# A change to a kernel

A Trainium2 kernel in raw Bass. Each change is traced through the code before it is run; then its result is given, and at the end why.

## The inputs

From the reference program:

~~~python
D_MODEL = 1024
BATCH = 1
SEQ = 512
DEPTH = 2
HEAD_DIM = 64
A_HEADS = 8
A_KV_HEADS = 2
B_HEADS = 8
B_KV_HEADS = 2
IDX_HEADS = 8
IDX_DIM = 64
WINDOW = 128
BLOCK = 128
TOPK_MAX = 256
ROPE_THETA = 10000.0
D_FF = ((-(-8 * D_MODEL // 3)) + 255) // 256 * 256
ALPHA = (2.0 * DEPTH) ** 0.25
BETA = (8.0 * DEPTH) ** -0.25
A_Q = A_HEADS * HEAD_DIM
A_KV = A_KV_HEADS * HEAD_DIM
B_Q = B_HEADS * HEAD_DIM
B_KV = B_KV_HEADS * HEAD_DIM
I_Q = IDX_HEADS * IDX_DIM
I_K = IDX_DIM
I_W = IDX_HEADS
_PIECES = [A_Q, A_KV, A_KV, B_Q, B_KV, B_KV, I_Q, I_K]
SPLITS = [int(v) for v in np.cumsum(_PIECES)]
D_IN = SPLITS[-1] + I_W
kernel_name = "hybrid_swa_sink_dsa_deepnorm_adaln"
_drawn_inputs = setup_inputs
def setup_inputs(seed: int = 0) -> dict:
    key = jax.random.key(seed)
    ks = jax.random.split(key, 20)
    f32 = jnp.float32
    nrm = lambda k, shape, s: jax.random.normal(k, shape, f32) * s
    x = nrm(ks[0], (BATCH, SEQ, D_MODEL), 1.0)
    c = nrm(ks[1], (BATCH, D_MODEL), 1.0)
    offset = jax.random.randint(ks[2], (BATCH, 1), 0, 1024, dtype=jnp.int32)
    positions = offset + jnp.arange(SEQ, dtype=jnp.int32)[None, :]
    w_ada = nrm(ks[3], (DEPTH, D_MODEL, 6 * D_MODEL), 0.5 * D_MODEL ** -0.5)
    b_ada = nrm(ks[4], (DEPTH, 6 * D_MODEL), 0.01)
    col_scale = np.ones((D_IN,), np.float32)
    col_scale[SPLITS[1]:SPLITS[2]] = BETA
    col_scale[SPLITS[4]:SPLITS[5]] = BETA
    w_in = nrm(ks[5], (DEPTH, D_MODEL, D_IN), D_MODEL ** -0.5) * jnp.asarray(col_scale)
    attn_sinks = nrm(ks[6], (DEPTH, A_HEADS), 1.0)
    g_a = 1.0 + nrm(ks[7], (DEPTH, A_Q), 0.02)
    g_b = 1.0 + nrm(ks[8], (DEPTH, B_Q), 0.02)
    w_o = nrm(ks[9], (DEPTH, A_Q + B_Q, D_MODEL), BETA * (A_Q + B_Q) ** -0.5)
    ln1_g = 1.0 + nrm(ks[10], (DEPTH, D_MODEL), 0.02)
    ln1_b = nrm(ks[11], (DEPTH, D_MODEL), 0.02)
    w_gate = nrm(ks[12], (DEPTH, D_MODEL, D_FF), D_MODEL ** -0.5)
    w_up = nrm(ks[13], (DEPTH, D_MODEL, D_FF), D_MODEL ** -0.5)
    w_down = nrm(ks[14], (DEPTH, D_FF, D_MODEL), BETA * D_FF ** -0.5)
    ln2_g = 1.0 + nrm(ks[15], (DEPTH, D_MODEL), 0.02)
    ln2_b = nrm(ks[16], (DEPTH, D_MODEL), 0.02)
    return {"x": x, "c": c, "positions": positions, "w_ada": w_ada, "b_ada": b_ada,
            "w_in": w_in, "attn_sinks": attn_sinks, "g_a": g_a, "g_b": g_b, "w_o": w_o,
            "ln1_g": ln1_g, "ln1_b": ln1_b, "w_gate": w_gate, "w_up": w_up, "w_down": w_down,
            "ln2_g": ln2_g, "ln2_b": ln2_b}
def setup_inputs(seed=0):
    import zlib
    import numpy as np
    out = dict(_drawn_inputs(seed))
    spreads = {}
    factors = {'attn_sinks': 4.013, 'g_a': 6.032, 'g_b': 5.72}
    for name, (base, spread) in spreads.items():
        noise = np.random.default_rng([zlib.crc32(name.encode()), seed]).standard_normal(out[name].shape)
        drawn = base * np.exp(spread * noise) if base else spread * noise
        out[name] = __import__('jax').numpy.asarray(drawn.astype(out[name].dtype))
    for name, factor in factors.items():
        out[name] = (out[name] * factor).astype(out[name].dtype)
    return out
~~~

## The kernel

This version passes the check below. Parts that the changes do not touch are left out, as marked.

~~~python
from contextlib import ExitStack
import numpy as np
import concourse.bass as bass
from concourse import mybir
F32 = mybir.dt.float32
F32R = mybir.dt.float32r
I32 = mybir.dt.int32
ALU = mybir.AluOpType
ACT = mybir.ActivationFunctionType
P = 128
D_MODEL, SEQ, DEPTH = 1024, 512, 2
HD = 64
HEADS = 8
KV_HEADS = 2
PAIRS = HEADS // KV_HEADS
TOPK = min(256, SEQ // 4)
# ... lines 17 to 20 left out
T = SEQ // P
KD = D_MODEL // P
# ... lines 23 to 25 left out
PW = 1024
CW = (512, 328, 512, 256, 512)
CK = (2, 2, 2, 4, 2)
CP = tuple(KD // k for k in CK)
C0P = tuple(sum(CP[:c]) for c in range(5))
WO_P = sum(CP)
GU_P = (WO_P + 8, WO_P + 8 + 2 * FG[0] + FG[0])
DN_P = (GU_P[0] + 2 * FG[0], GU_P[1] + 2 * FG[1])
NP = DN_P[1] + FG[1]
RING = 4
assert NP % RING == 0 and NP == 92 and D_MODEL == 1024 and SEQ == 512
PHASES = [(C0P[c], CP[c]) for c in range(5)] + [(WO_P, 4), (WO_P + 4, 4)]
# ... lines 38 to 40 left out
BANKS = {0: 0, 1: 4, 2: 0, 3: 0, WO0: 0, WO1: 4, DN00: 0, DN01: 4, DN10: 4, DN11: 0}
GU_BANK = (4, 0)
UNITS = [("A", t) for t in range(T)] + [("B", 0), ("B", 1), ("B", 3), ("B", 2)]
IDX_TILES = (3, 2, 1)
# ... lines 45 to 47 left out
P_RING = 4
QB_BANK = 5
QB_FREE = 40
PT_RING = 4
# ... lines 52 to 67 stand in the diff
CUT = -3.1e38
NEG = -1.0e38
# ... lines 70 to 73 left out
def build_trunk(nc, x, c_col, positions, inv_freq, weights, w_ada, b_ada, ln_col, ln_row, sinks, g_col, out):
    with ExitStack() as ctx:
        def sb(name, shape, dt=F32, on=ctx):
            return on.enter_context(nc.sbuf_tensor(name, shape, dt))
        def sem(name):
            return ctx.enter_context(nc.semaphore(name))
        bank = [ctx.enter_context(nc.psum_tensor(f"bank{i}", [P, 512], F32)) for i in range(8)]
        w_raw = sb("w_raw", [P, RING, PW])
        w_hi = sb("w_hi", [P, RING, PW], F32R)
        w_lo = sb("w_lo", [P, RING, PW], F32R)
        xs = sb("xs", [P, T, D_MODEL])
        hT_hi = sb("hT_hi", [P, KD, SEQ], F32R)
        hT_lo = sb("hT_lo", [P, KD, SEQ], F32R)
        scratch = sb("scratch", [P, PW])
        ada_w = sb("ada_w", [P, RING, PW])
        ada_acc = sb("ada_acc", [P, 2, PW])
        gt_row = sb("gt_row", [P, D_MODEL])
        g_row = sb("g_row", [P, D_MODEL])
        b_row = sb("b_row", [P, D_MODEL])
        ident = sb("ident", [P, P])
        ones = sb("ones", [P, P])
# ... lines 95 to 98 left out
        modb = sb("modb", [P, 6 * DEPTH, KD])
        mod = sb("mod", [P, 6 * DEPTH, KD])
# ... lines 101 to 116 left out
        with ExitStack() as att:
            pq = sb("pq", [P, 2, T, 512], on=att)
            pk = sb("pk", [P, T, 256], on=att)
            v_b = sb("v_b", [P, T, P + HD], on=att)
            v_a = sb("v_a", [P, T, P + HD], on=att)
            wi = sb("wi", [P, T, HEADS], on=att)
            qT = sb("qT", [P, 2, PAIRS, SEQ], on=att)
            kiT = sb("kiT", [P, SEQ], on=att)
# ... lines 125 to 131 stand in the diff
        with ExitStack() as ffn:
            gu_hi = sb("gu_hi", [P, FG[0], SEQ], F32R, on=ffn)
# ... lines 134 to 150 left out
        piece_used = sem("piece_used")
        tile_done = sem("tile_done")
# ... lines 153 to 158 left out
        proj_evac = sem("proj_evac")
# ... lines 160 to 162 left out
        roped = sem("roped")
        roped_dve = sem("roped_dve")
# ... lines 165 to 168 left out
        qk_transposed = sem("qk_transposed")
        qk_ready = sem("qk_ready")
        idx_scored = sem("idx_scored")
        relu_done = sem("relu_done")
        idx_acc = sem("idx_acc")
# ... lines 174 to 195 left out
        ada_used = sem("ada_used")
        mod_taken = sem("mod_taken")
        mod_reduced = sem("mod_reduced")
        gt_diag = sem("gt_diag")
        gt_spread = sem("gt_spread")
        gt_taken = sem("gt_taken")
# ... lines 202 to 212 left out
        def slot(l, p):
            return (l * NP + p) % RING
        def place(q, t):
            return WO0_ORDER.index(t) if q == WO0 else t
        def wait_phase(eng, l, q, t):
            if place(q, t) < T - 1:
                eng.wait_ge(tile_done, l * 33 + 3 * q + place(q, t) + 1)
            else:
                eng.wait_ge(piece_used, used(l, PHASES[q][0] + PHASES[q][1] - 1))
# ... lines 222 to 225 left out
        def at_tile(stage, t):
            return T * stage + t + 1
# ... lines 228 to 234 stand in the diff
            return 8 * l + u + 1
        def at_z(l, q, t):
            return 24 * l + 4 * (q - WO0) + t + 1
# ... lines 238 to 244 stand in the diff
            return bank[3 + n % 2] if n < QB_FREE else bank[(QB_BANK, 3, 4)[(n - QB_FREE) % 3]]
        def on_dve(u, h):
# ... lines 247 to 256 left out
            i = 8 * u + h - n
            return None if i < 0 else (i // 8, i % 8)
# ... lines 259 to 265 stand in the diff
            heads, (v, a, b) = rope_views(c, t)
            n = HD // 2
            def over_heads(table, d0, d1):
                return table[:, t, d0:d1].unsqueeze(1).to_broadcast([P, heads, d1 - d0])
            engine.tensor_tensor(b[:, :, 0:n], v[:, :, n:HD], over_heads(sin_t, 0, n), ALU.mult)
# ... lines 271 to 297 left out
        def _(pool):
            fetched = [2 * KD]
            def ada_fetch(upto):
                while fetched[0] < upto:
                    n = fetched[0]
                    if n >= RING:
                        pool.wait_ge(ada_used, n - RING + 1)
                    pool.dma_start(ada_w[:, n % RING, :], w_ada[n // KD, n % KD]).then_inc(ada_in[n % RING], 16)
                    fetched[0] += 1
# ... lines 307 to 311 left out
            def rope(l, c, t):
                pool.wait_ge(proj_evac, at_chunk(l, c, t))
                if at_roped(l, c, t) > 1:
                    pool.wait_ge(roped, at_roped(l, c, t) - 1)
                rotate(nc.gpsimd, c, t).then_inc(rotated, 1)
                pool.wait_ge(rotated, at_roped(l, c, t))
                rotate_sum(nc.gpsimd, c, t).then_inc(roped, 1)
# ... lines 319 to 350 left out
            nc.gpsimd.memset(ones[:], 1.0).then_inc(consts, 1)
# ... lines 352 to 358 left out
            for l in range(DEPTH):
# ... lines 360 to 362 left out
                for t in range(T):
                    rope(l, 0, t)
                    if l == 0:
                        ada_fetch(3 * KD + t + 1)
                pool.wait_ge(roped, at_roped(l, 0, T - 1))
                for g in range(KV_HEADS):
                    other = slice((1 - g) * HD, (2 - g) * HD)
# ... lines 370 to 380 stand in the diff
                        rsqrt(l, (i - LAG_ROOT) // 8)
                    if i in AFFINE_AT and l > 0:
                        affine(2 * l, AFFINE_AT.index(i))
                    if i in GAIN_AT:
                        gain(l, GAIN_AT.index(i))
# ... lines 386 to 403 left out
        def _(pe):
            nc.tensor.sem_inc(piece_used, RING)
            def wait_piece(l, p):
                pe.wait_ge(hi_ready, converted(l, p))
                pe.wait_ge(lo_ready, converted(l, p))
            def split_product(dst, a_hi, a_lo, b_hi, b_lo, first, last):
                pe.matmul(dst, a_hi, b_hi, start=first, stop=False)
                pe.matmul(dst, a_hi, b_lo, start=False, stop=False)
                return pe.matmul(dst, a_lo, b_hi, start=False, stop=last)
            def transpose_x(stage, t, b0):
# ... lines 414 to 420 left out
                    pe.wait_ge(h_scaled_act, at_tile(stage, t - 2))
                for k in range(KD):
                    m = pe.transpose(bank[b0 + 2 * (t % 2) + k // 4][:, (k % 4) * P:(k % 4 + 1) * P],
                                     xs[:, t, k * P:(k + 1) * P], ident[:])
                m.then_inc(x_transposed, 1)
            def reduce_mod(g, b):
                if g == 0:
                    pe.wait_ge(consts, 4)
                pe.wait_ge(ada_used, (g + 1) * KD)
                for k in range(KD):
                    m = pe.matmul(bank[b][:, k:k + 1], ada_acc[:, g % 2, k * P:(k + 1) * P], ones[:, 0:1],
                                  start=True, stop=True)
                m.then_inc(mod_reduced, 1)
            def spread_gate(l, which, b):
                pe.wait_ge(gt_diag, 2 * l + which + 1)
                for half in range(2):
                    m = pe.matmul(bank[b + half][:], ones[:], scratch[:, half * 512:(half + 1) * 512],
                                  start=True, stop=True)
                m.then_inc(gt_spread, 1)
            def accumulate(l, q, j0, j1, a_hi, a_lo, nk, width, wait_tile):
                p0, n = PHASES[q]
                for j in range(j0, j1):
                    wait_piece(l, p0 + j)
                    s = slot(l, p0 + j)
                    for t in range(T):
                        if j == 0:
                            wait_tile(t)
                        rows = slice(t * P, (t + 1) * P)
# ... lines 449 to 458 left out
            def finish_tile(l, q, t, a_hi, a_lo, wait_tile):
                p0, n = PHASES[q]
                rows = slice(t * P, (t + 1) * P)
# ... lines 462 to 476 left out
            def project_first(l):
                p0, n = PHASES[0]
                for pair in range(2):
                    for j in range(n):
# ... lines 481 to 483 left out
                        for t in (2 * pair, 2 * pair + 1):
# ... lines 485 to 488 left out
                            rows = slice(t * P, (t + 1) * P)
# ... lines 490 to 494 left out
                            if t == T - 1:
                                m.then_inc(piece_used, 1)
                            elif j == n - 1:
                                m.then_inc(tile_done, 1)
                        if pair == 0 and j == 1:
                            transpose_x(2 * l, T - 1, 4)
            def project(l, c, j0, j1):
                def wait_tile(t):
                    if c == 1:
                        pe.wait_ge(h_scaled_dve, scaled_dve(2 * l, T - 1))
                        pe.wait_ge(h_scaled_act, at_tile(2 * l, T - 1))
# ... lines 506 to 511 stand in the diff
                    pe.wait_ge(yT_hi, at_unit(l, n))
                    pe.wait_ge(yT_lo, at_unit(l, n))
                elif kind == "qb":
# ... lines 515 to 545 stand in the diff
                n = 8 * u + h
                if n < 2:
                    pe.wait_ge(qk_ready, at_chunk(l, 3, T - 1))
                    pe.wait_ge(proj_evac, at_chunk(l, 3, T - 1))
                else:
                    pe.wait_ge(masked, at_head(l, u, h) - (2 if n < QB_FREE else 3))
                if n == QB_FREE:
                    pe.wait_ge(proj_evac, at_chunk(l, 4, T - 1))
                if kind == "B" and h == 0:
                    pe.wait_ge(qk_ready, at_chunk(l, 4, t))
# ... lines 556 to 558 left out
                pe.matmul(s_bank(n)[:, 0:hi - lo], qT[:, a, h // 2, t * P:(t + 1) * P],
                          kT[:, a, h % 2, lo:hi], start=True, stop=True).then_inc(scored, 1)
# ... lines 561 to 568 stand in the diff
                for b in range((hi - lo) // P):
                    m = pe.transpose(bank[6 + h % 2][:, b * P:(b + 1) * P],
                                     prob[:, n % P_RING, b * P:(b + 1) * P], ident[:])
                m.then_inc(p_transposed, 1)
            def head_values(l, u, h):
# ... lines 574 to 576 left out
                if h == 0:
                    if u >= 2:
                        pe.wait_ge(y_ready, at_unit(l, u - 2))
                    else:
                        pe.wait_ge(proj_evac, at_chunk(l, 3, T - 1))
# ... lines 582 to 595 left out
            def project_qb(l, t, j):
                p = PHASES[4][0] + j
                if t == 0:
                    wait_piece(l, p)
                if j == 0 and t > 0:
                    pe.wait_ge(proj_evac, at_chunk(l, 4, t - 1))
                rows = slice(t * P, (t + 1) * P)
                s = slot(l, p)
                for kk in range(CK[4]):
                    k = j * CK[4] + kk
                    cols = slice(kk * CW[4], (kk + 1) * CW[4])
                    m = split_product(bank[QB_BANK][:], hT_hi[:, k, rows], hT_lo[:, k, rows],
                                      w_hi[:, s, cols], w_lo[:, s, cols], k == 0, k == KD - 1)
                if t == T - 1:
                    m.then_inc(piece_used, 1)
                elif j == CP[4] - 1:
                    m.then_inc(tile_done, 1)
            def out_first(l, t):
                p0, n = PHASES[WO0]
# ... lines 615 to 619 left out
                rows = slice(t * P, (t + 1) * P)
                for j in range(n):
# ... lines 622 to 629 left out
                    if t == WO0_ORDER[-1]:
                        m.then_inc(piece_used, 1)
                if t != WO0_ORDER[-1]:
                    m.then_inc(tile_done, 1)
            def attention(l):
                in_bank2 = ("chunk", 3)
                for i in range(64 + LAG_Y):
# ... lines 637 to 640 left out
                    if i in QB_STEPS:
                        project_qb(l, QB_STEPS.index(i) // CP[4], QB_STEPS.index(i) % CP[4])
                    if 0 <= i - LAG_V < 64:
                        head_values(l, (i - LAG_V) // 8, (i - LAG_V) % 8)
# ... lines 645 to 651 stand in the diff
                        in_bank2 = ("y", (i - LAG_Y) // 8)
            def gate_up(l, g):
                s0 = slot(l, GU_P[g])
# ... lines 655 to 694 left out
            def down(l, g, half):
                q = DN00 + 2 * g + half
                last = (g, half) == (1, 1)
                def wait_tile(t):
# ... lines 699 to 709 left out
                    elif q == DN10:
                        pe.wait_ge(z_done, at_z(l, DN01, t))
                        if t == T - 1:
                            pe.wait_ge(mod_taken, 6 * DEPTH)
# ... lines 714 to 718 left out
                if not last:
                    accumulate(l, q, 2 if q == DN00 else 0, PHASES[q][1], gu_hi, gu_lo, 2, 512, wait_tile)
                    return
                accumulate(l, q, 0, PHASES[q][1] - 4, gu_hi, gu_lo, 2, 512, wait_tile)
# ... lines 723 to 726 left out
            reduce_mod(0, 0)
            reduce_mod(1, 1)
            for t in range(T - 1):
                transpose_x(0, t, 4)
# ... lines 731 to 762 stand in the diff
                wait_pT(pe, l, 7, 7)
# ... lines 764 to 769 stand in the diff
                    if t == 0:
                        pe.wait_ge(z_done, at_z(l, WO0, T - 1))
# ... lines 772 to 780 left out
        def _(act):
            conv = [0]
            def convert(l, upto):
                while conv[0] < min(l * NP + upto, DEPTH * NP):
                    p = conv[0]
                    if WO_P <= p % NP < WO_P + 8:
                        act.wait_ge(weight_gained, 8 * l + p % NP - WO_P + 1)
                    else:
                        act.wait_ge(raw_in[p % RING], 16 * (p // RING + 1))
                    act.wait_ge(piece_used, p + 1)
                    nc.scalar.activation(w_hi[:, p % RING, :], w_raw[:, p % RING, :], ACT.Copy).then_inc(hi_ready, 1)
                    conv[0] += 1
            def build_h(stage, t, b0, upto):
# ... lines 794 to 812 left out
                nc.scalar.activation(hT_hi[:, :, t * P:(t + 1) * P],
                                     scratch[:].rearrange("p (k s) -> p k s", k=KD), ACT.Copy).then_inc(h_hi, 1)
            def evacuate(l, c, t):
# ... lines 816 to 826 stand in the diff
                    if l > 0:
                        act.wait_ge(qk_transposed, at_chunk(l - 1, 3, t))
                    for d in range(2):
                        nc.scalar.activation(pk[:, t, d * HD:(d + 1) * HD], src[:, 0:HD], ACT.Copy)
                    nc.scalar.activation(pk[:, t, P:2 * P], src[:, HD:HD + P], ACT.Copy)
                    nc.scalar.activation(v_b[:, t, 0:P], src[:, HD + P:HD + 2 * P], ACT.Copy)
                    nc.scalar.activation(v_b[:, t, P:P + HD], src[:, HD + P:2 * HD + P], ACT.Copy)
                    nc.scalar.activation(wi[:, t, :], src[:, HD + 2 * P:HD + 2 * P + HEADS], ACT.Copy,
                                         scale=HEADS ** -0.5 * HD ** -0.5).then_inc(proj_evac, 1)
                else:
                    act.wait_ge(qk_transposed, at_chunk(l, 1, t))
# ... lines 838 to 871 stand in the diff
                act.wait_ge(masked, at_head(l, u, h))
                p = prob[:, n % P_RING, 0:hi - lo]
                nc.scalar.activation(p, p, ACT.Exp, scale=-1.0, bias=nmax[:, u % 2, h:h + 1],
                                     accum_out=rowsum[:, u % 2, h:h + 1]).then_inc(probs, 1)
            def copy_p(l, u, h):
                lo, hi = keys_of(UNITS[u])
                act.wait_ge(p_transposed, at_head(l, u, h))
                if before := back(u, h, PT_RING):
                    act.wait_ge(av_done, at_head(l, *before))
# ... lines 881 to 895 left out
            def split_y(l, u):
# ... lines 897 to 899 left out
                nc.scalar.activation(hT_hi[:, k0:k0 + 4, t * P:(t + 1) * P],
                                     bank[2][:].rearrange("p (k s) -> p k s", k=4), ACT.Copy).then_inc(yT_hi, 1)
            def attention(l):
                for i in range(64 + LAG_SPLIT):
# ... lines 904 to 912 left out
                    if i - 1 in QB_STEPS[CP[4] - 1::CP[4]]:
                        evacuate(l, 4, QB_STEPS.index(i - 1) // CP[4])
                    for lag, part in ((LAG_NORM, square_y), (LAG_SCALE, scale_y), (LAG_SPLIT, split_y)):
# ... lines 916 to 922 stand in the diff
                p0 = GU_P[g]
                f0 = gu_before(l, g)
                s0 = slot(l, p0)
                with act.Fori(0, FG[g] // 2) as i:
                    for f in range(2):
                        act.wait_ge(piece_used, i * 4 + used(l, p0 + 2 * f))
                        nc.scalar.activation(silu_g[:, f, :], bank[GU_BANK[g] + 2 * f][:], ACT.Silu)\
                            .then_inc(gate_read, 1)
                        for j in (2 * f + 4, 2 * f + 5):
                            s = (s0 + j) % RING
                            act.wait_ge(raw_in[s], i * 16 + 16 * ((l * NP + p0 + j) // RING + 1))
                            act.wait_ge(piece_used, i * 4 + (l * NP + p0 + j + 1))
                            nc.scalar.activation(w_hi[:, s, :], w_raw[:, s, :], ACT.Copy).then_inc(hi_ready, 1)
# ... lines 936 to 942 left out
            for dst, src in ((modb[:], b_ada), (lnc[:], ln_col), (gcol[:], g_col)):
                act.dma_start(dst, src).then_inc(small_in, 16)
            act.dma_start(nsink[:], sinks.to_broadcast([P, DEPTH, HEADS])).then_inc(small_in, 16)
# ... lines 946 to 952 left out
            for l in range(DEPTH):
                for c in range(2):
# ... lines 955 to 980 stand in the diff
                for t in range(2):
                    build_h(2 * l + 1, t, 0, 0)
                convert(l, GU_P[0] + 3)
# ... lines 984 to 996 left out
        def _(dve):
# ... lines 998 to 1004 left out
            def convert(l, upto):
                while conv[0] < min(l * NP + upto, DEPTH * NP):
                    p = conv[0]
                    dve.wait_ge(hi_ready, p + 1)
                    if WO_P + 4 <= p % NP < WO_P + 8:
                        dve.wait_ge(weight_gained, 8 * l + p % NP - WO_P + 1)
                        dve.wait_ge(lo_ready, p)
                    nc.vector.tensor_tensor(w_lo[:, p % RING, :], w_raw[:, p % RING, :],
                                            w_hi[:, p % RING, :].bitcast(F32), ALU.subtract).then_inc(lo_ready, 1)
                    conv[0] += 1
            def ada_group(g, k0=0, k1=KD):
                for k in range(k0, k1):
                    n = g * KD + k
                    if k > 0:
                        dve.wait_ge(ada_used, n)
                    ada_piece(n, k, g)
            def ada_piece(n, k, g):
# ... lines 1022 to 1025 left out
                if k == 0:
                    if g >= 2:
                        dve.wait_ge(mod_reduced, g - 1)
                    nc.vector.tensor_scalar(ada_acc[:, g % 2, :], ada_w[:, n % RING, :], cc[:, 1, 0:1], None,
                                            ALU.mult).then_inc(ada_used, 1)
                else:
                    nc.vector.scalar_tensor_tensor(out=ada_acc[:, g % 2, :], in0=ada_w[:, n % RING, :],
                                                   scalar=cc[:, 1, k:k + 1], in1=ada_acc[:, g % 2, :],
                                                   op0=ALU.mult, op1=ALU.add).then_inc(ada_used, 1)
            def take_mod(g, b):
                dve.wait_ge(mod_reduced, g + 1)
                nc.vector.tensor_tensor(mod[:, g, :], bank[b][:, 0:KD], modb[:, g, :], ALU.add)\
                    .then_inc(mod_taken, 1)
                dve.wait_ge(mod_taken, g + 1)
            def h_coefficients(stage):
                l, second = stage // 2, stage % 2
                sh, sc = mod[:, 6 * l + 3 * second, :], mod[:, 6 * l + 3 * second + 1, :]
                nc.vector.scalar_tensor_tensor(out=hcoef[:, stage, 0, :], in0=sc, scalar=1.0,
                                               in1=lnc[:, stage, 0, :], op0=ALU.add, op1=ALU.mult)
# ... lines 1045 to 1049 left out
            def gate_diagonal(l, which):
                g = 6 * l + (GT1, GT2)[which]
                if which == 0:
                    dve.wait_ge(roped, at_roped(l, 4, T - 1))
# ... lines 1054 to 1077 left out
            def split_h(stage, t):
                dve.wait_ge(h_hi, at_tile(stage, t))
                cols = slice(t * P, (t + 1) * P)
                nc.vector.tensor_tensor(hT_lo[:, :, cols], scratch[:].rearrange("p (k s) -> p k s", k=KD),
                                        hT_hi[:, :, cols].bitcast(F32), ALU.subtract).then_inc(h_lo, 1)
            def rope(l, c, t):
                dve.wait_ge(proj_evac, at_chunk(l, c, t))
                if at_roped(l, c, t) > 1:
                    dve.wait_ge(roped_dve, at_roped(l, c, t) - 1)
                step(rotate(nc.vector, c, t))
                rotate_sum(nc.vector, c, t).then_inc(roped_dve, 1)
            def add_index_head(l, i, h):
                t = IDX_TILES[i]
# ... lines 1091 to 1097 stand in the diff
                    nc.vector.tensor_scalar(sc, part, weight, None, ALU.mult).then_inc(idx_acc, 1)
                else:
                    nc.vector.scalar_tensor_tensor(out=sc, in0=part, scalar=weight, in1=sc, op0=ALU.mult, op1=ALU.add)\
                        .then_inc(idx_acc, 1)
                dve.wait_ge(idx_acc, n + 1)
                if h == HEADS - 1:
                    own = scores[:, SC_AT[t] + t * P:SC_AT[t] + w]
                    step(nc.vector.tensor_tensor(own, own, band[:, P:2 * P], ALU.add))
                    top_step[t] = steps[0]
# ... lines 1107 to 1119 left out
            def top_rounds(r0, r1):
                for r in range(r0, r1):
                    for t in IDX_TILES:
                        top_max(t)
                    for t in IDX_TILES:
                        top_replace(t)
# ... lines 1126 to 1188 left out
            def residual(l, q, t, first):
                half = (q - WO0) % 2
# ... lines 1191 to 1297 left out
            def attention(l):
                for i in range(64 + LAG_SPLIT):
# ... lines 1300 to 1313 left out
                            copy_p(l, u, h)
                    for lag, part in ((LAG_NORM, norm_y), (LAG_ROOT, ask_root), (LAG_SPLIT, split_y)):
# ... lines 1316 to 1322 stand in the diff
                f0 = gu_before(l, g)
                s0 = slot(l, p0)
                with_ada = (l, g) == (0, 0)
                def low_half(i, j):
                    s = (s0 + j) % RING
                    dve.wait_ge(hi_ready, i * 4 + converted(l, p0 + j))
# ... lines 1329 to 1383 left out
            for l in range(DEPTH):
# ... lines 1385 to 1390 left out
                if l == 0:
                    ada_group(3, 0, 2)
                convert(l, C0P[2] + 2)
                if l == 0:
# ... lines 1395 to 1423 stand in the diff
                convert(l, WO_P + 6)
                for t in WO0_ORDER[:2]:
                    residual(l, WO0, t, True)
                    convert(l, WO_P + 7 + WO0_ORDER.index(t))
# ... lines 1428 to 1435 stand in the diff
                last_tiles(l, WO1, 0)
                feed(l, 0)
# ... lines 1438 to 1482 left out
    for half in range(2):
        cols = slice(half * HALF, (half + 1) * HALF)
# ... lines 1485 to 1504 left out
def kernel(x, c, positions, w_ada, b_ada, w_in, attn_sinks, g_a, g_b, w_o,
# ... lines 1506 to 1515 left out
    rows = np.stack([np.stack([g, b]) for l in range(DEPTH)
                     for g, b in ((ln1_g[l], ln1_b[l]), (ln2_g[l], ln2_b[l]))])
    before = np.concatenate([np.stack([one, zero])[None], rows[:-1]])
# ... lines 1519 to 1541 left out
~~~

## The check

Each version is built for the chip and then run in the instruction-level simulator with its race detector on. The run must end, and the outputs must be finite and agree with the reference within bounds. A version can fail by a data race, a semaphore race, a deadlock, NaN or inf, wrong values, a read of memory that it has not written, or a refusal by the build. The simulator fills memory that was never written with NaN and refuses most reads of bytes that still belong to an earlier tile. The race detector takes semaphore waits and drains, with what follows from them, as order. Queue order serves between TensorE's matmuls and transposes, except in the row-tile case below; on another engine it does not order a compute instruction's write after an earlier compute instruction's read, whatever the distance. It also counts as data races, when nothing orders them, two engines on one PSUM bank and 32-partition quadrant, reads included; two matmuls from different row tiles of one tiling mode into one bank and quadrant; and two Pool instructions in which different Q7 cores both read or both write the same 16 partitions, the cores being counted from each operand's start partition. A wait on an engine's compute instruction covers its earlier compute instructions. Most reads of SBUF or PSUM bytes last written under another tensor's name are refused, padding included.

## Change 1, to the kernel above

~~~diff
--- before.py
+++ after.py
@@ -52,16 +52,18 @@
 DVE_HEADS = (3, 7)
 LAG_T, LAG_V = 3, 5
 LAG_NORM, LAG_ROOT, LAG_SCALE, LAG_Y, LAG_SPLIT = 6, 7, 8, 11, 12
-QB_STEPS = tuple(1 + 7 * n // 3 for n in range(T * CP[4]))
+QB_FRONT = 2
+QB_STEPS = (None,) * QB_FRONT + tuple(1 + 5 * n // 2 for n in range(T * CP[4] - QB_FRONT))
 ROPE_AT = tuple(QB_STEPS[CP[4] * t + CP[4] - 1] + 2 for t in range(T))
 QB_AT = tuple(r + 3 for r in ROPE_AT[:-1]) + (ROPE_AT[-1] + 7,)
-ASIDE_AT = tuple(range(42, 58, 2))
+ASIDE_AT = (12, 18, 24, 30, 42, 46, 50, 54, 64, 65, 66, 67)
+ASIDE_FROM = 3 * KD + 4
 WO_AT = (42, 47, 52, 57)
 GAIN_AT = (39, 44, 49, 54, 58, 60, 62, 64)
-AFFINE_AT = (0, 15, 23, 31)
-EARLY_ROUNDS = 3
-ROUND_TILES = {3 * n: (IDX_TILES if n < 6 else (3, 1)) for n in range(TOPK // 8 - EARLY_ROUNDS)}
-ROUND_TILES.update({41 + 2 * n: (2,) for n in range(TOPK // 8 - EARLY_ROUNDS - 6)})
+AFFINE_AT = (0, 8, 18, 28)
+EARLY_ROUNDS = 1
+ROUND_TILES = {5 * n // 2: (IDX_TILES if n < 4 else (3, 1)) for n in range(TOPK // 8 - EARLY_ROUNDS)}
+ROUND_TILES.update({42 + n: (2,) for n in range(TOPK // 8 - EARLY_ROUNDS - 4)})
 MASKS_AT = {37: (3, 1), 54: (2,)}
 SH1, SC1, GT1, SH2, SC2, GT2 = range(6)
 TAKEN = -3.3e38
@@ -125,7 +127,6 @@
             kT = sb("kT", [P, 2, KV_HEADS, SEQ], on=att)
             scores = sb("scores", [P, SC_W], on=att)
             pT = sb("pT", [P, PT_RING, 512], on=att)
-        rel = pq[:, 0]
         prob = pq[:, 1]
         y = gt_row[:].rearrange("p (b n) -> p b n", b=2)
         angles = pq[:, 1, 0:2]
@@ -228,7 +229,7 @@
         def at_chunk(l, c, t):
             return 20 * l + 4 * c + t + 1
         def at_roped(l, c, t):
-            return (8 * l + c + t + 1) if c in (0, 4) else (12 * l + 4 * (c - 1) + t + 1)
+            return (12 * l if c % 2 == 0 else 8 * l) + 4 * (c // 2) + t + 1
         def at_head(l, u, h):
             return 64 * l + 8 * u + h + 1
         def at_unit(l, u):
@@ -238,7 +239,9 @@
         def rs_index(l, r):
             return 16 * l + r
         def qk_bank(c, t):
-            return 2 if c == 4 else 4 + t
+            return {0: 4 + t, 2: (4, 6, 7, 4)[t], 4: 2}[c]
+        def index_bank(h):
+            return bank[4 + (h + 2) % 4]
         def gu_before(l, g):
             return l * FC + g * FG[0]
         def s_bank(n):
@@ -259,7 +262,7 @@
         def rope_views(c, t):
             heads = (8, 4, 8, 2, 8)[c]
             v = pk[:, t, 0:heads * HD] if c in (1, 3) else pq[:, (c // 2) % 2, t, :]
-            parts = scratch if c in (0, 4) else gt_row
+            parts = scratch if c % 2 == 0 else gt_row
             return heads, [a.rearrange("p (h d) -> p h d", h=heads)
                            for a in (v, parts[:, 0:heads * HD], parts[:, 512:512 + heads * HD])]
         def rotate(engine, c, t):
@@ -370,11 +373,13 @@
                     nc.gpsimd.memset(kT[other, :, g, :], 0.0).then_inc(keys_zeroed, 1)
                     pool.wait_ge(keys_zeroed, 2 * l + g + 1)
                 if l == 0:
-                    ada_fetch(4 * KD + RING)
+                    ada_fetch(ASIDE_FROM + RING)
                     pool.wait_ge(small_in, 16 * 6)
+                for t in range(T):
+                    rope(l, 2, t)
                 for i in range(64 + LAG_ROOT):
                     if i in ASIDE_AT and l == 0:
-                        ada_fetch(4 * KD + RING + ASIDE_AT.index(i) + 1)
+                        ada_fetch(ASIDE_FROM + RING + ASIDE_AT.index(i) + 1)
                     if i in ROPE_AT:
                         rope(l, 4, ROPE_AT.index(i))
                     if (i - LAG_ROOT) % 8 == 7 and i > LAG_ROOT:
@@ -506,6 +511,40 @@
                     else:
                         pe.wait_ge(proj_evac, at_chunk(l, (None, None, 0, 2, 3)[c], t))
                 accumulate(l, c, j0, j1, hT_hi, hT_lo, CK[c], CW[c], wait_tile)
+            def finish_queries(l, t):
+                p0, n = PHASES[2]
+                rows = slice(t * P, (t + 1) * P)
+                for j in range(2, n):
+                    if t == 0:
+                        wait_piece(l, p0 + j)
+                    s = slot(l, p0 + j)
+                    for kk in range(CK[2]):
+                        k = j * CK[2] + kk
+                        cols = slice(kk * CW[2], (kk + 1) * CW[2])
+                        m = split_product(bank[BANKS[2] + t][:], hT_hi[:, k, rows], hT_lo[:, k, rows],
+                                          w_hi[:, s, cols], w_lo[:, s, cols], False, k == KD - 1)
+                    if t == T - 1:
+                        m.then_inc(piece_used, 1)
+                if t < T - 1:
+                    m.then_inc(tile_done, 1)
+            def project_keys(l, j, tiles):
+                p = PHASES[3][0] + j
+                s = slot(l, p)
+                for t in tiles:
+                    if t == 0:
+                        wait_piece(l, p)
+                    if j == 0:
+                        pe.wait_ge(proj_evac, at_chunk(l, 2, t))
+                    rows = slice(t * P, (t + 1) * P)
+                    for kk in range(CK[3]):
+                        k = j * CK[3] + kk
+                        cols = slice(kk * CW[3], (kk + 1) * CW[3])
+                        m = split_product(bank[BANKS[3] + t][:, 0:CW[3]], hT_hi[:, k, rows], hT_lo[:, k, rows],
+                                          w_hi[:, s, cols], w_lo[:, s, cols], k == 0, k == KD - 1)
+                    if t == T - 1:
+                        m.then_inc(piece_used, 1)
+                    elif j == CP[3] - 1:
+                        m.then_inc(tile_done, 1)
             def wait_bank2(l, before):
                 kind, n = before
                 if kind == "y":
@@ -515,31 +554,45 @@
                     pe.wait_ge(qk_ready, at_chunk(l, 4, n))
                 else:
                     pe.wait_ge(proj_evac, at_chunk(l, 3, T - 1))
-            def transpose_qk(l, c, t, before=None):
-                pe.wait_ge(roped if c in (0, 4) else roped_dve, at_roped(l, c, t))
+                    if l == 0:
+                        pe.wait_ge(mod_taken, 3)
+            def transpose_q(l, c, t, before=None):
+                pe.wait_ge(roped, at_roped(l, c, t))
                 if c == 0:
                     pe.wait_ge(proj_evac, at_chunk(l, 1, t))
                 elif c == 2:
-                    pe.wait_ge(relu_done, 24 * (l + 1))
-                elif c < 4:
-                    pe.wait_ge(qk_ready, at_chunk(l, c - 1, t))
+                    pe.wait_ge(idx_acc, 24 * (l + 1))
+                    if t == T - 1:
+                        pe.wait_ge(qk_ready, at_chunk(l, 2, 0))
                 else:
                     wait_bank2(l, before)
-                for j in range((4, 2, 4, 1, 4)[c]):
-                    src = pk[:, t, j * P:(j + 1) * P] if c in (1, 3) else pq[:, (c // 2) % 2, t, j * P:(j + 1) * P]
-                    m = pe.transpose(bank[qk_bank(c, t)][:, j * P:(j + 1) * P], src, ident[:])
+                for j in range(4):
+                    m = pe.transpose(bank[qk_bank(c, t)][:, j * P:(j + 1) * P],
+                                     pq[:, (c // 2) % 2, t, j * P:(j + 1) * P], ident[:])
                 m.then_inc(qk_transposed, 1)
-            def index_scores(l):
-                for i, t in enumerate(IDX_TILES):
-                    for h in range(HEADS):
-                        n = 24 * l + 8 * i + h
-                        if i == 0 and h < 4:
-                            pe.wait_ge(qk_ready, at_chunk(l, 1, T - 1))
-                        else:
-                            pe.wait_ge(relu_done, n - 3)
-                        g = 64 * (h % 2)
-                        pe.matmul(bank[4 + h % 4][:, 0:(t + 1) * P], qT[g:g + HD, 0, h // 2, t * P:(t + 1) * P],
-                                  kiT[g:g + HD, 0:(t + 1) * P], start=True, stop=True).then_inc(idx_scored, 1)
+            def transpose_keys(l, c, t):
+                pe.wait_ge(roped_dve, at_roped(l, c, t))
+                if t == 0:
+                    if c == 1:
+                        pe.wait_ge(qk_ready, at_chunk(l, 0, 1))
+                    else:
+                        pe.wait_ge(proj_evac, at_chunk(l, 3, 0))
+                for j, b in enumerate((4, 5) if c == 1 else (0,)):
+                    m = pe.transpose(bank[b][:, t * P:(t + 1) * P], pk[:, t, j * P:(j + 1) * P], ident[:])
+                m.then_inc(qk_transposed, 1)
+            def index_scores(l, i, h0, h1):
+                t = IDX_TILES[i]
+                for h in range(h0, h1):
+                    n = 24 * l + 8 * i + h
+                    if i == 0 and h < 3:
+                        pe.wait_ge(qk_ready, at_chunk(l, 1, 0))
+                    elif i == 0 and h == 3:
+                        pe.wait_ge(qk_ready, at_chunk(l, 1, T - 1))
+                    else:
+                        pe.wait_ge(idx_acc, n - 3)
+                    g = 64 * (h % 2)
+                    pe.matmul(index_bank(h)[:, 0:(t + 1) * P], qT[g:g + HD, 0, h // 2, t * P:(t + 1) * P],
+                              kiT[g:g + HD, 0:(t + 1) * P], start=True, stop=True).then_inc(idx_scored, 1)
             def head_scores(l, u, h):
                 kind, t = UNITS[u]
                 lo, hi = keys_of(UNITS[u])
@@ -561,8 +614,6 @@
             def transpose_p(l, u, h):
                 lo, hi = keys_of(UNITS[u])
                 pe.wait_ge(probs, at_head(l, u, h))
-                if l == 0 and (u, h) < (0, 2):
-                    pe.wait_ge(mod_taken, 4)
                 if before := back(u, h, 2):
                     wait_pT(pe, l, *before)
                 n = 8 * u + h
@@ -645,7 +696,7 @@
                     if i - 64 - LAG_V in (0, 1):
                         out_first(l, WO0_ORDER[i - 64 - LAG_V])
                     if i in QB_AT:
-                        transpose_qk(l, 4, QB_AT.index(i), in_bank2)
+                        transpose_q(l, 4, QB_AT.index(i), in_bank2)
                         in_bank2 = ("qb", QB_AT.index(i))
                     if (i - LAG_Y) % 8 == 7 and i > LAG_Y:
                         transpose_y(l, (i - LAG_Y) // 8, in_bank2)
@@ -731,32 +782,38 @@
             for l in range(DEPTH):
                 project_first(l)
                 project(l, 1, 0, 4)
-                project(l, 2, 0, 2)
-                for t in range(T):
-                    transpose_qk(l, 0, t)
-                for t in range(T):
-                    transpose_qk(l, 1, t)
-                index_scores(l)
-                project(l, 2, 2, 4)
-                project(l, 3, 0, 2)
-                for t in range(T):
-                    transpose_qk(l, 2, t)
-                for t in range(T):
-                    transpose_qk(l, 3, t)
+                project(l, 2, 0, 1)
+                for t in range(T):
+                    transpose_q(l, 0, t)
+                project(l, 2, 1, 2)
+                for t in range(T):
+                    transpose_keys(l, 1, t)
+                for t in range(T):
+                    index_scores(l, t // 2, 4 * (t % 2), 4 * (t % 2) + 4)
+                    finish_queries(l, t)
+                index_scores(l, 2, 0, 4)
+                project_keys(l, 0, (0, 1))
+                index_scores(l, 2, 4, 8)
+                project_keys(l, 0, (2, 3))
+                project_keys(l, 1, range(T))
+                for t in range(T):
+                    transpose_q(l, 2, t)
+                for j in range(QB_FRONT):
+                    project_qb(l, 0, j)
                 if l == 0:
-                    pe.wait_ge(qk_ready, at_chunk(l, 3, T - 1))
-                    reduce_mod(2, 6)
-                    reduce_mod(3, 7)
+                    pe.wait_ge(proj_evac, at_chunk(l, 3, 2))
+                    reduce_mod(2, 2)
+                for t in range(T):
+                    transpose_keys(l, 3, t)
                 attention(l)
                 def wait_wo1(t):
                     if t == 0:
                         pe.wait_ge(gt_taken, 2 * l + 1)
-                        pe.wait_ge(mod_taken, 4)
                         pe.wait_ge(masked, at_head(l, 7, 7))
                         wait_pT(pe, l, 7, 6)
                         wait_pT(pe, l, 7, 7)
-                    if l == 0 and t == 3:
-                        pe.wait_ge(mod_taken, 5)
+                    if l == 0 and t >= 2:
+                        pe.wait_ge(mod_taken, t + 2)
                 out_first(l, WO0_ORDER[2])
                 pe.wait_ge(masked, at_head(l, 7, 7))
                 wait_pT(pe, l, 7, 6)
@@ -764,6 +821,7 @@
                 spread_gate(l, 0, 5)
                 out_first(l, WO0_ORDER[3])
                 if l == 0:
+                    reduce_mod(3, 6)
                     reduce_mod(4, 7)
                 for t in range(T):
                     finish_tile(l, WO1, t, hT_hi, hT_lo, wait_wo1)
@@ -816,11 +874,9 @@
                 wait_phase(act, l, c, t)
                 src = bank[QB_BANK if c == 4 else BANKS[c] + t]
                 if c in (0, 2, 4):
-                    if c == 4:
-                        act.wait_ge(idx_acc, 24 * (l + 1))
-                    elif l > 0 and c == 0:
+                    if l > 0 and c == 0:
                         act.wait_ge(qk_transposed, at_chunk(l - 1, 4, t))
-                    elif l > 0:
+                    elif l > 0 and c == 2:
                         act.wait_ge(p_transposed, 64 * l)
                     nc.scalar.activation(pq[:, (c // 2) % 2, t, :], src[:], ACT.Copy).then_inc(proj_evac, 1)
                 elif c == 1:
@@ -838,34 +894,25 @@
                     nc.scalar.activation(pk[:, t, 0:P], src[:, 0:P], ACT.Copy)
                     nc.scalar.activation(v_a[:, t, 0:P], src[:, P:2 * P], ACT.Copy)
                     nc.scalar.activation(v_a[:, t, P:P + HD], src[:, P:P + HD], ACT.Copy).then_inc(proj_evac, 1)
-            def copy_qk(l, c, t):
+            def copy_q(l, c, t):
                 act.wait_ge(qk_transposed, at_chunk(l, c, t))
                 if c == 4 and t == 0:
                     act.wait_ge(idx_scored, 24 * (l + 1))
-                n = (4, 2, 4, 1, 4)[c]
-                cols = slice(t * P, (t + 1) * P)
-                if c in (1, 3):
-                    src = bank[qk_bank(c, t)]
-                    if c == 1:
-                        nc.scalar.activation(kiT[:, cols], src[:, 0:P], ACT.Copy)
-                    for g in range(KV_HEADS):
-                        half = slice(g * HD, (g + 1) * HD)
-                        m = nc.scalar.activation(kT[half, c // 2, g, cols], src[half, (n - 1) * P:n * P], ACT.Copy)
-                    m.then_inc(qk_ready, 1)
-                    return
-                dst = qT[:, (c // 2) % 2, :, cols]
-                nc.scalar.activation(dst, bank[qk_bank(c, t)][:, 0:n * P].rearrange("p (j s) -> p j s", j=n), ACT.Copy)\
+                nc.scalar.activation(qT[:, (c // 2) % 2, :, t * P:(t + 1) * P],
+                                     bank[qk_bank(c, t)][:].rearrange("p (j s) -> p j s", j=4), ACT.Copy)\
                     .then_inc(qk_ready, 1)
+            def copy_keys(l, c):
+                act.wait_ge(qk_transposed, at_chunk(l, c, T - 1))
+                if c == 1:
+                    nc.scalar.activation(kiT[:], bank[4][:], ACT.Copy).then_inc(qk_ready, 1)
+                for g in range(KV_HEADS):
+                    half = slice(g * HD, (g + 1) * HD)
+                    nc.scalar.activation(kT[half, c // 2, g, :], bank[5 if c == 1 else 0][half, :], ACT.Copy)\
+                        .then_inc(qk_ready, 1 if (c, g) == (1, 0) else 2)
             def relu(l, i, h):
-                n = 24 * l + 8 * i + h
-                act.wait_ge(idx_scored, n + 1)
-                if 8 * i + h >= P_RING:
-                    act.wait_ge(idx_acc, n - P_RING + 1)
-                else:
-                    act.wait_ge(qk_transposed, at_chunk(l, 0, T - 1))
-                w = (IDX_TILES[i] + 1) * P
-                nc.scalar.activation(rel[:, (8 * i + h) % P_RING, 0:w], bank[4 + h % 4][:, 0:w], ACT.Relu)\
-                    .then_inc(relu_done, 1)
+                act.wait_ge(idx_scored, 24 * l + 8 * i + h + 1)
+                part = index_bank(h)[:, 0:(IDX_TILES[i] + 1) * P]
+                nc.scalar.activation(part, part, ACT.Relu).then_inc(relu_done, 1)
             def exponential(l, u, h):
                 lo, hi = keys_of(UNITS[u])
                 n = 8 * u + h
@@ -916,7 +963,7 @@
                         if (i - lag) % 8 == 7 and i > lag:
                             part(l, (i - lag) // 8)
                     if i in QB_AT:
-                        copy_qk(l, 4, QB_AT.index(i))
+                        copy_q(l, 4, QB_AT.index(i))
                     if i in WO_AT:
                         convert(l, WO_P + WO_AT.index(i) + 1)
             def feed(l, g):
@@ -955,26 +1002,25 @@
                     convert(l, C0P[c + 1] + 2)
                     for t in range(T):
                         evacuate(l, c, t)
-                    convert(l, C0P[c + 1] + 3)
-                for t in range(T):
-                    copy_qk(l, 0, t)
-                for t in range(T):
-                    copy_qk(l, 1, t)
-                for i in range(len(IDX_TILES)):
-                    for h in range(HEADS):
-                        relu(l, i, h)
-                convert(l, C0P[4] + 1)
-                for t in range(T):
-                    evacuate(l, 2, t)
-                convert(l, C0P[4] + 2)
+                    convert(l, C0P[c + 1] + 3 + c)
+                for t in range(T):
+                    copy_q(l, 0, t)
+                convert(l, C0P[3] + 1)
+                copy_keys(l, 1)
+                for n in range(6):
+                    for h in range(4):
+                        relu(l, n // 2, 4 * (n % 2) + h)
+                    if n == 0:
+                        convert(l, C0P[3] + 2)
+                    elif n <= T:
+                        evacuate(l, 2, n - 1)
+                convert(l, C0P[4] + 3)
                 for t in range(T):
                     evacuate(l, 3, t)
-                convert(l, C0P[4] + 3)
-                for t in range(T):
-                    copy_qk(l, 2, t)
-                for t in range(T):
-                    copy_qk(l, 3, t)
+                for t in range(T):
+                    copy_q(l, 2, t)
                 convert(l, C0P[4] + 4)
+                copy_keys(l, 3)
                 attention(l)
                 for t in range(T):
                     convert(l, WO_P + 4 + t + 1)
@@ -1091,7 +1137,7 @@
                 w = (t + 1) * P
                 n = 24 * l + 8 * i + h
                 dve.wait_ge(relu_done, n + 1)
-                part = rel[:, (8 * i + h) % P_RING, 0:w]
+                part = index_bank(h)[:, 0:w]
                 sc = scores[:, SC_AT[t]:SC_AT[t] + w]
                 weight = wi[:, t, h:h + 1]
                 if h == 0:
@@ -1316,7 +1362,8 @@
                         if (i - lag) % 8 == 7 and i > lag:
                             part(l, (i - lag) // 8)
                     if i in ASIDE_AT and l == 0:
-                        ada_group(4, ASIDE_AT.index(i), ASIDE_AT.index(i) + 1)
+                        n = ASIDE_FROM + ASIDE_AT.index(i)
+                        ada_group(n // KD, n % KD, n % KD + 1)
                 conv[0] += 4
             def feed(l, g):
                 p0 = GU_P[g]
@@ -1395,29 +1442,20 @@
                     ada_group(3, 2, 4)
                 for t in range(T):
                     rope(l, 1, t)
-                convert(l, C0P[2] + 3)
-                for i in range(len(IDX_TILES)):
-                    for h in range(HEADS):
-                        add_index_head(l, i, h)
                 convert(l, C0P[3])
-                if l == 0:
-                    ada_group(3, 4, 6)
-                    convert(l, C0P[3] + 1)
-                    ada_group(3, 6, KD)
-                top_rounds(0, 1)
-                convert(l, C0P[3] + 1)
-                top_rounds(1, 2)
-                convert(l, C0P[4] + 1)
-                for t in range(T):
-                    rope(l, 2, t)
+                for n in range(6):
+                    for h in range(4):
+                        add_index_head(l, n // 2, 4 * (n % 2) + h)
+                    if n < 2:
+                        convert(l, C0P[3] + n + 1)
                 convert(l, C0P[4] + 2)
+                top_rounds(0, EARLY_ROUNDS)
+                convert(l, C0P[4] + 3)
                 for t in range(T):
                     rope(l, 3, t)
-                top_rounds(2, EARLY_ROUNDS)
                 convert(l, C0P[4] + 4)
                 if l == 0:
-                    take_mod(2, 6)
-                    take_mod(3, 7)
+                    take_mod(2, 2)
                 attention(l)
                 gate_diagonal(l, 0)
                 take_gate(l, 0, 5)
@@ -1428,8 +1466,8 @@
                 for t in WO0_ORDER[2:]:
                     residual(l, WO0, t, True)
                 if l == 0:
+                    take_mod(3, 6)
                     take_mod(4, 7)
-                if l == 0:
                     h_coefficients(1)
                 else:
                     h_coefficients(3)
~~~

### Trace

1. Hunks, in order.
- Constants: QB steps with a front of 2, ASIDE_AT/ASIDE_FROM, rounds, AFFINE_AT.
- `rel` removed.
- `at_roped`: chunks 0, 2, 4 on `roped`, chunks 1, 3 on `roped_dve`.
- `qk_bank` and `index_bank`.
- `rope_views`: chunk 2 moves from `gt_row` to `scratch`.
- Pool: fetch counts, and rope 2 moved to Pool.
- PE: new `finish_queries`, `project_keys`, `transpose_q`, `transpose_keys` and split `index_scores`; a `mod_taken` wait in `wait_bank2`; one dropped from `transpose_p`.
- PE main: order, `reduce_mod(2, 2)`, then `reduce_mod(3, 6)` after `spread_gate(l, 0, 5)`; `wait_wo1` waits.
- ACT: evacuation waits, `copy_q`, `copy_keys`, relu in place in PSUM, new order.
- DVE: index heads read PSUM, ada pieces moved into attention, rounds, `take_mod` places.

2. Schedule tables. QB_STEPS = None, None, 1, 3, 6, 8, 11, 13, 16, 18, 21, 23, 26, 28, 31, 33, with no duplicate. ROPE_AT = 5, 15, 25, 35 and QB_AT = 8, 18, 28, 42. Unit 6 (B, tile 3) starts at head 48, after 42. TOPK is 128, so 16 rounds: 1 early, 15 at 0, 2, 5 ... 35 for tiles 3 and 1, before the masks at 37. Tile 2 has 4 of those and 11 more at 42..52, before 54. The counts agree.

3. Rope counters. Pool ropes 0, 2, 4 in that order: `12l + 4*(c//2) + t + 1` gives 1..4, 5..8, 9..12. DVE ropes 1, 3 give 1..4, 5..8 with `8l`. Chunk 2 scratch use follows chunk 0 on Pool through `pool.wait_ge(roped, at_roped(l, c, t) - 1)`. `gate_diagonal` waits for `at_roped(l, 4, T - 1)`, the last of these.

4. `qk_ready` counts. Chunk 0 gives 4. `copy_keys(l, 1)` adds 1, 1, 2, so kiT lands at 5 = `at_chunk(0, 1, 0)` and the end is 8. Chunk 2 ends at 12; chunk 3 adds 2 and 2, giving 16; chunk 4 reaches 20. All match `at_chunk`.

5. Do the index scores collide with key copies? Heads 0, 1, 2 use banks 6, 7, 4; head 3 uses bank 5. Heads 0..2 wait for kiT (value 5), which follows the four q copies (banks 6, 7 read) and the bank 4 read. Head 3 waits for value 8, after both kT copies of bank 5. Later heads wait `idx_acc` n-3, which says the head four earlier, on the same bank, was read by DVE. DVE itself waits `relu_done`. Closed.

6. Piece flow, with C0P = 0, 4, 8, 12, 14. ACT converts piece 12 after piece 8 is used and 13 after piece 9 is used; both are used before the index scores. DVE's `convert(l, C0P[3])` makes 10 and 11 available before the index heads, and 12 and 13 follow the first two groups. `finish_queries(t)` releases `tile_done` for t = 0..2 and `piece_used` for pieces 10, 11 at t = 3. ACT then evacuates after groups 1..4. `project_keys(l, 0, (2, 3))` needs tile 3's evacuation, which ACT does after relu group 4, already issued by PE. Piece 16 needs piece 12 used, then available. No cycle appears.

7. Banks entering attention. `transpose_q(l, 2, t)` writes 4, 6, 7, 4 after `idx_acc` 24(l+1), and t = 3 waits for the first copy of bank 4. `project_qb` in bank 5 follows the same wait. Chunk 3 key transposes go to bank 0 after `proj_evac` of tile 0. Heads 0 and 1 wait for `at_chunk(l, 3, T - 1)` on both `qk_ready` and `proj_evac`, so banks 0, 3, 4, 6, 7 are drained.

8. `reduce_mod(2, 2)` waits `proj_evac` for chunk 3 tile 2, the bank 2 reader. The next bank 2 writer is `transpose_q(l, 4, 0)` through `wait_bank2`, which now waits `mod_taken` 3 in layer 0. That line closes it. At steps 18 and 42 both a query transpose and a y transpose fall due; the second waits `qk_ready` of the first, which ACT copies in the same step. No hang.

9. Ada flow. DVE does 28 pieces before attention, then 12 at ASIDE_AT: 28..39. Pool fetches up to 32 beforehand, the last needing `ada_used` 28, then 33..44 one per step. Piece n = 32 needs `ada_used` 29, given by DVE's first aside. Step 67 is inside Pool's 71 and DVE's 76 steps.

10. Removing `rel` also removes the `idx_acc` wait in the chunk 4 evacuation. That write to `pq[:, 0, t]` now only has to follow chunk 0's transposes, which ACT waited for in `copy_q(l, 0, t)`. Closed. The `prob` rows follow chunk 2's transposes through `scored`.

11. Where do mods 3 and 4 go now? The PE order after attention is `spread_gate(l, 0, 5)`, `out_first(l, WO0_ORDER[3])`, then for l = 0 `reduce_mod(3, 6)`, `reduce_mod(4, 7)`. `spread_gate` runs `for half in range(2)` and writes `bank[b + half][:]`, so with b = 5 it fills banks 5 and 6. DVE runs `gate_diagonal(l, 0)` then `take_gate(l, 0, 5)`, the consumer of those banks, and signals `gt_taken`.

12. What holds `reduce_mod(3, 6)` back from bank 6? Its only applicable wait is `pe.wait_ge(ada_used, (g + 1) * KD)` = 32. DVE reaches 32 at its fourth aside, step 30, long before `gate_diagonal`. `reduce_mod(4, 7)` needs 40, reached at step 67; it uses bank 7 and misses the spread. PE's wait for `gt_taken` 2l + 1 stands only in `wait_wo1(0)`, which is invoked by `finish_tile`, after both reductions.

13. Could `out_first` order it? Lines 615 to 619 of that helper are not shown. Its output belongs to BANKS[WO0] = 0..3, so it has no visible need for the gate, and `wait_wo1` still asks for `gt_taken` itself. The `masked` and `wait_pT` waits before it concern attention only. Before the change only bank 7 was used here, clear of 5 and 6.

14. Consequence: eight TensorE matmuls write `bank[6][:, 0:8]` on all partitions with nothing printed ordering them after DVE's `take_gate` read of bank 6. The Trainium skill's PSUM page says TensorE and VectorE on one bank and quadrant must be kept apart by semaphore. If the matmuls land first, eight gate columns would also be replaced by partial mod values. DVE's later `take_mod(3, 6)` waits for the reduction, but that is the other direction.

15. Remaining: the changed `wait_wo1` waits `mod_taken` 4 at t = 2 (bank 6) and 5 at t = 3 (bank 7), which protect the mod reads from WO1, not the gate from the mod. `take_mod(3, 6)` comes after the residuals of WO0 without needing WO1, so no deadlock.

16. Weighing: schedules, counters, index path and key path close. The unordered bank 6 reuse in layer 0, between `spread_gate(0, 0, 5)`'s reader and `reduce_mod(3, 6)`, remains. The race detector looks for missing order, so a favourable timing does not save it. The forecast is a data race, with the hidden `out_first` waits the only doubt.

Verdict before the run: it fails with a data race (chance of passing: 8 in 100).

### Result

The version failed with a data race.

~~~text
PsumBankConflict: PSUM bank conflict (core 0): PE WRITE(bank6) and the earlier DVE READ(bank6) both use PSUM bank 6, partitions 0-31, and nothing orders them: the earlier instruction is DVE instruction #442 and engine PE is only synchronized with DVE instructions through #440.
Prior Instruction I-8872 : DVE TensorCopy out=[dt.float32@gt_row_set+512:[[1024, 128], [1, 512]]] in=[dt.float32@bank6_set:[[512, 128], [1, 512]]]  update:S[gt_taken]++1
Current Instruction I-2201 :  PE Matmult wait:S[ada_used]>=32 out=[dt.float32@bank6_set:[[512, 128], [1, 1]]] in=[dt.float32@ones_set:[[128, 128], [1, 1]], dt.float32@ada_acc_set+1024:[[2048, 128], [1, 128]]] start_tensor_calc=True stop_tensor_calc=True tile_size=(128, 128) tile_position=(0, 0) 
~~~

## Trying a fix

Step 12 found this fault. `PE Matmult` I-2201, waiting only for `ada_used` 32, is `reduce_mod(3, 6)`; DVE #442, whose update is `gt_taken`, is the bank 6 copy of `take_gate(l, 0, 5)`. The repair tried here puts that count before the reduction; `reduce_mod(4, 7)` follows it.

~~~diff
--- before.py
+++ after.py
@@ -822,4 +822,5 @@
                 out_first(l, WO0_ORDER[3])
                 if l == 0:
+                    pe.wait_ge(gt_taken, 2 * l + 1)
                     reduce_mod(3, 6)
                     reduce_mod(4, 7)
~~~

The awaited increment is attached to the bank 6 read itself, so PE cannot write there before it. DVE calls `take_gate(l, 0, 5)` before the residuals and before `take_mod(3, 6)`, and needs only the spread already issued; `wait_wo1` asks for the same count just afterwards, so no cycle is added. No semaphore count changes. The remaining risk is a second fault in the new schedule, such as a missing order in left-out lines. Chance of passing: 82 in 100.

The patched version passed the check.

The run confirms that ordering `reduce_mod(3, 6)` after `gt_taken` passes the check; the patched version was not run on a chip. The patch cures the fault. It gives up overlap of both reductions with DVE's gate copies, `reduce_mod(4, 7)` included. The wait could also stand ahead of `if l == 0`, replacing the one in `wait_wo1`. The forecast that DVE "needs only the spread already issued" guessed at the left-out body of `take_gate`.

## Why change 1 failed

The deciding rule is in the Trainium skill's PSUM page: TensorE and VectorE accesses must be ordered per bank and quadrant. The earlier kernel reduced groups 2 and 3 before attention, and its only reduction at this place went to bank 7. A chip is exposed too: a collision error with wrong reads, or eight overwritten gate columns. Whether timing brings the accesses together is not run.

The trace in hindsight. The right cause was reached before the run. Steps 11, 12 and 14 decided it and hold. Recounted and agreeing: the QB steps, 16 rounds for each tile, `qk_ready` 5, 8, 12, 16, 20, and ada pieces 28..39. Step 13 left the unprinted `out_first` waits open; the message settles that they do not order the pair. The patched version keeps the schedules, counters and key path that the trace closed, and its pass showed no second fault.

To carry over. When a write to PSUM is moved behind another producer, list every bank that producer fills, the `b + half` ones included, and find the wait on its reader ahead of the new write. A wait on the write's own inputs does not by itself order it against the bank's previous reader.
